# A change to a kernel

A Trainium2 kernel in Tile. Each change is traced through the code before it is run; then its result is given, and at the end why.

## The inputs

From the reference program:

~~~python
D_MODEL = 1024
BATCH = 1
SEQ = 512
DEPTH = 2
N_MIXERS = 3
HEAD_DIM = 64
EPS = 1e-6
NEG_INF = -1e30
A_HEADS = D_MODEL // HEAD_DIM
A_WINDOWS = (128, 512, 2048)
A_DILATIONS = (1, 4, 16)
A_GROUPS = len(A_WINDOWS)
ROPE_THETA = 500000.0
ROPE_DIMS = HEAD_DIM // 4
B_CONV_WIDTH = 3
C_Q_HEADS = D_MODEL // HEAD_DIM
C_KV_HEADS = 4
C_THETA = 10000.0
Q_BLOCK = 128
GRID_W = 64
D_FF = 4 * D_MODEL
N_A = len(range(0, DEPTH, N_MIXERS))
N_B = len(range(1, DEPTH, N_MIXERS))
N_C = len(range(2, DEPTH, N_MIXERS))
kernel_name = "hybrid_dilated_conv_axial_gqa_encoder"
_drawn_inputs = setup_inputs
def setup_inputs(seed: int = 0) -> dict:
    key = jax.random.key(seed)
    ks = jax.random.split(key, 20)
    D, Dh = D_MODEL, HEAD_DIM
    nrm = lambda k, shape, fan_in: jax.random.normal(k, shape, jnp.float32) * (fan_in ** -0.5)
    gain = lambda k, shape: 1.0 + 0.02 * jax.random.normal(k, shape, jnp.float32)
    c_cols = (C_Q_HEADS + 2 * C_KV_HEADS) * Dh
    return {
        "x": jax.random.normal(ks[0], (BATCH, SEQ, D), jnp.float32),
        "norm1": gain(ks[1], (DEPTH, D)),
        "norm2": gain(ks[2], (DEPTH, D)),
        "a_wqkv": nrm(ks[3], (N_A, D, A_GROUPS * 3 * D), D),
        "a_q_gain": gain(ks[4], (N_A, A_GROUPS, Dh)),
        "a_k_gain": gain(ks[5], (N_A, A_GROUPS, Dh)),
        "a_wo": nrm(ks[6], (N_A, D, D), D),
        "b_win": nrm(ks[7], (N_B, D, 3 * D), D),
        "b_conv": nrm(ks[8], (N_B, B_CONV_WIDTH, D), B_CONV_WIDTH),
        "b_wout": nrm(ks[9], (N_B, D, D), D),
        "c_wqkv": nrm(ks[10], (N_C, D, c_cols), D),
        "c_q_gain": gain(ks[11], (N_C, Dh)),
        "c_k_gain": gain(ks[12], (N_C, Dh)),
        "c_wo": nrm(ks[13], (N_C, D, D), D),
        "mlp_w1": nrm(ks[14], (DEPTH, D, D_FF), D),
        "mlp_w2": nrm(ks[15], (DEPTH, D_FF, D), D_FF),
    }
def setup_inputs(seed=0):
    import zlib
    import numpy as np
    out = dict(_drawn_inputs(seed))
    spreads = {}
    factors = {'norm1': 2.676, 'a_q_gain': 8.0, 'a_k_gain': 8.0, 'norm2': 3.435}
    for name, (base, spread) in spreads.items():
        noise = np.random.default_rng([zlib.crc32(name.encode()), seed]).standard_normal(out[name].shape)
        drawn = base * np.exp(spread * noise) if base else spread * noise
        out[name] = __import__('jax').numpy.asarray(drawn.astype(out[name].dtype))
    for name, factor in factors.items():
        out[name] = (out[name] * factor).astype(out[name].dtype)
    return out
~~~

## The kernel

This version passes the check below. Parts that the changes do not touch are left out, as marked.

~~~python
import heapq
from contextlib import ExitStack
import numpy as np
import concourse.bass as bass
import concourse.tile as tile
from concourse import mybir
from concourse._compat import with_exitstack
from concourse.masks import make_identity
F32 = mybir.dt.float32
R32 = mybir.dt.float32r
I32 = mybir.dt.int32
AF = mybir.ActivationFunctionType
ALU = mybir.AluOpType
AX = mybir.AxisListType
PSUM = bass.MemoryType.PSUM
DRAM = bass.MemoryType.DRAM
S = 512
D = 1024
FF = 4096
KT = D // 128
EPS = 1e-6
NEG = -1e30
NPAIR = 8
_C2M = (np.arange(128) + 112) % 128
_KEYC = (32 * np.arange(4)[:, None] + 16 + 16 * (np.arange(128) // 64) + np.arange(128) % 16) % 128
_KEYR = np.arange(128) // 16 % 4
def _constants():
# ... lines 28 to 35 left out
    p = np.arange(128)
    for n, b in enumerate((0, 1, 3)):
        tq = 4 * _C2M[32 * b + p % 32] + p // 32
        tk = np.concatenate([4 * _C2M[_KEYC[j]] + _KEYR for j in ((b - 1, b) if b else (0, 3))])
        m0[:, n] = np.where(np.abs(tq[:, None] - tk[None, :]) <= 64, 0.0, NEG)
    m12 = np.zeros((128, 2, 128), np.float32)
    dm = _C2M[:, None] - _C2M[None, :]
    m12[:, 0] = np.where(np.abs(dm) <= 64, 0.0, NEG)
    m12[:, 1] = np.where(dm % 4 == 0, 0.0, NEG)
    return {"rope": rope.reshape(128, 4, 32), "m0": m0, "m12": m12.reshape(128, 256)}
_P = dict(sqA=0.2, rsA=0.8, mulA=1.8, dmA=0.3, TA=5.2, dT=0.4, sqB=0.2, rsB=0.65, mulB=1.2, dmB=0.2, TB=3.4, S0=0.4, dS=1.0,
          S12=4.4, dS12=0.6, E=(6.6, 8.2), dE=0.2, dN=0.08, P=(9.8, 12.6), dP=0.6, lP=1.2, qA=0, qB=0, pA=2, pB=2, pN=0, vA=0, vB=0)
PLACES = [
    _P, _P, _P, _P,
    dict(sqA=0.1, rsA=0.8, mulA=1.2, dmA=0.3, TA=3.2, dT=0.3, sqB=0.2, rsB=0.65, mulB=1.2, dmB=0.2, TB=2.8, S0=1.6,
         dS=0.56, S12=3.7, dS12=0.37, E=(5.0, 5.38), dE=0.02, dN=0.04, P=(7.0, 8.54), dP=0.4, lP=0.69, qA=0, qB=0, pA=2,
         pB=1, pN=6, vA=0, vB=0),
]
@with_exitstack
def trunk_kernel(ctx, tc, x, norm1, norm2, wqkv, qgain, kgain, wo, win, conv, wout, w1, w2, c_rope, c_m0, c_m12, out):
    nc = tc.nc
    pe, act, dve, pool, sync = nc.tensor, nc.scalar, nc.vector, nc.gpsimd, nc.sync
    ctx.enter_context(tc.manual_schedule())
    def ptile(p, shape, dt, name, **kw):
        return p.tile(shape, dt, name=name, **kw)
    def f32(ap):
        return ap.bitcast(F32)
    blocks, loads = [], []
    tasks = []
    count, clock, now = [0], [0.0], [0.0]
    def at(pos, fn):
        count[0] += 1
        heapq.heappush(tasks, (pos, count[0], fn))
    def after(d, fn):
        at(now[0] + d, fn)
    const = ctx.enter_context(tc.tile_pool(name="const", bufs=1))
    wp = ctx.enter_context(tc.tile_pool(name="wp", bufs=1))
    dram = ctx.enter_context(tc.tile_pool(name="dram", bufs=1, space=DRAM))
    stacks = {}
    def open_pool(key, side="left", **kw):
        es = stacks.setdefault(key, ExitStack())
        return es.enter_context(tc.tile_pool(name=f"{key}{len(stacks)}", side=side, reuse_waits="tile", **kw))
    def close_pool(key):
        stacks.pop(key).close()
    def add_unit(cols, load, stat_mov, nb, alloc, width, done, begin=None, kblocks=((0, 1), (2, 3), (4, 5), (6, 7))):
        unit = {}
        ks = [k for b in kblocks for k in b]
        for i, blk in enumerate(kblocks):
            def emit(ws, blk=blk):
                if blk[0] == ks[0]:
                    if begin:
                        begin()
                    unit["ps"] = [alloc(n) for n in range(nb)]
                ops = []
                for n in range(nb):
                    for kt, (wh, wl) in zip(blk, ws):
                        prs = stat_mov(kt, wh, wl, n)
                        for q, (a, b) in enumerate(prs):
                            def mm(n=n, a=a, b=b, st=(kt == ks[0] and q == 0), sp=(kt == ks[-1] and q == len(prs) - 1)):
                                pe.matmul(unit["ps"][n][:, :width], a, b, start=st, stop=sp)
                                if sp:
                                    done(n, unit["ps"][n])
                            ops.append(mm)
                return ops
            size = len(blk) * nb * width / 2048.0
            blocks.append(dict(first=len(loads), n=len(blk), emit=emit, start=clock[0], size=size))
            clock[0] += size
            for kt in blk:
                loads.append((cols, lambda raw, kt=kt: load(raw, kt)))
    ident = ptile(const, [128, 128], F32, "ident")
    cols = ptile(const, [128, 64], F32, "cols")
    ones = ptile(const, [128, 128], R32, "ones")
    small = ptile(const, [128, 24], F32, "small")
    rcol, epsq, ss0 = (small[:, 4 * i:4 * i + 4] for i in range(3))
    G1, G2, CW, QG, KG = 0, 16, 32, 56, 59
    def rsqrt(y, v, ti, t):
# ... lines 112 to 114 left out
        for _ in range(3):
            dve.tensor_mul(t, y, y)
            dve.scalar_tensor_tensor(t, t, -0.5, v, op0=ALU.mult, op1=ALU.mult)
            dve.scalar_tensor_tensor(y, t, 1.5, y, op0=ALU.add, op1=ALU.mult)
    oTp = open_pool("oT", side="right", bufs=1)
    oT = [ptile(oTp, [128, S], F32, f"oT{p}") for p in range(NPAIR)]
    hgp = open_pool("hgA", side="right", bufs=1)
    hgA = [(ptile(hgp, [128, S], R32, f"hgh{k}"), ptile(hgp, [128, S], R32, f"hgl{k}")) for k in range(KT)]
    ab = open_pool("attn", bufs=1)
    tabA = ptile(ab, [128, 2, 4, 4, 2, 16], F32, "tabA")
    tabB = ptile(ab, [128, 2, 4, 2, 2, 16], F32, "tabB")
    msk0 = ptile(ab, [128, 3, 256], F32, "msk0")
    msk12 = ptile(ab, [128, 256], F32, "msk12")
    rawA = [ptile(ab, [128, 4, 128], F32, f"rawA{r}") for r in range(4)]
    rawB = [ptile(ab, [128, 2, 128], F32, f"rawB{r}") for r in range(4)]
    stA = ptile(ab, [128, 5, 32], F32, "stA")
    stB = ptile(ab, [128, 5, 16], F32, "stB")
    qk = {}
    for nm, w in (("q0", 512), ("k0", 512), ("q1", 512), ("q2", 512), ("k1", 1024), ("k2", 1024)):
        qk[nm] = (ptile(ab, [128, w], R32, nm + "h"), ptile(ab, [128, w], R32, nm + "l"))
    v0 = ptile(ab, [128, 4, 4, 128], R32, "v0")
    sm0 = ptile(ab, [128, 2, 4, 256], F32, "sm0")
    sm12 = ptile(ab, [128, 2, 4, 256], F32, "sm12")
    mxs = ptile(ab, [128, 2, 8, 8], F32, "mxs")
    psG = open_pool("psG", side="right", space=PSUM, bufs=4)
    psT = open_pool("psT", space=PSUM, bufs=3)
    psO = open_pool("psO", space=PSUM, bufs=1)
    xs = dram.tile([KT, 128, S], F32, name="xs")
    v0d = [dram.tile([4, 144, 512], F32, name=f"v0d{i}") for i in range(NPAIR // 2)]
    xr = x[0].rearrange("(m r) d -> m r d", r=4)
    outr = out[0].rearrange("(m r) d -> m r d", r=4)
    wq5 = wqkv[0].rearrange("k (g w n) -> k g w n", g=3, w=3)
    xt = sm0.rearrange("p a b c -> p (a b) c").rearrange("p (h r) c -> p h r c", h=2)
    def xblk(r, kt):
        return xtile[kt // 4][:, r, 128 * (kt % 4):128 * (kt % 4) + 128]
    xtile = [sm0.rearrange("p h b c -> p (h b c)").rearrange("p (r c) -> p r c", r=4),
             sm12.rearrange("p h b c -> p (h b c)").rearrange("p (r c) -> p r c", r=4)]
    def load_x(lo, hi):
        dst = xtile[lo // 512][:, :, lo % 512:lo % 512 + hi - lo]
        sync.dma_start(dst[16:128], xr[0:112, :, lo:hi])
        sync.dma_start(dst[0:16], xr[112:128, :, lo:hi])
    def setup():
        vec = ptile(ab, [16, 128], F32, "vec", tag="tmpO")
        act.dma_start(vec, norm1.rearrange("l (k c) -> (l k) c", c=128))
        load_x(0, 128)
        load_to(1)
# ... lines 161 to 167 left out
        make_identity(nc, ident)
        act.activation(small[:, 12:13], ident[:, 0:1], AF.Exp)
        warm = ptile(psT, [128, 512], F32, "st")
        for i in range(12):
            pe.transpose(warm[:, 128 * (i % 4):128 * (i % 4) + 128], ident, ident)
        pv = ptile(psT, [128, 512], F32, "st")
        pe.transpose(pv[:, :16], vec, ident[:16, :16])
        dve.tensor_copy(cols[:, :16], pv[:, :16])
    def setup2():
        box["v"] = vec = ptile(ab, [64, 128], F32, "vec2", tag="tmpO")
        sync.dma_start(vec[0:16], norm2.rearrange("l (k c) -> (l k) c", c=128))
        sync.dma_start(vec[16:40], conv[0].rearrange("w (k c) -> (w k) c", c=128))
        for h in range(2):
            sync.dma_start(vec[40:43, 64 * h:64 * h + 64], qgain[0])
            sync.dma_start(vec[43:46, 64 * h:64 * h + 64], kgain[0])
        box["gb"] = gb = ptile(ab, [128, 2, 3, 16], F32, "gb", tag="tmpR1", bufs=2)
        box["rope"] = ptile(ab, [128, 4, 32], F32, "rope", tag="tmpR2", bufs=2)
        sync.dma_start(gb[:, 0], qgain[0, :, 0:16].partition_broadcast(128))
        sync.dma_start(gb[:, 1], kgain[0, :, 0:16].partition_broadcast(128))
        sync.dma_start(box["rope"], c_rope)
        sync.dma_start(msk0, c_m0)
        sync.dma_start(msk12, c_m12)
    def tables(ty):
        gb, rope = box["gb"], box["rope"]
        dst, w = (tabA, ty) if ty < 4 else (tabB, ty - 4)
        g = gb[:, ty % 2, ty // 2]
        for h in range(2):
            for a in range(2):
                s = slice(8 * a, 8 * a + 8)
                o = slice(8 * (1 - a), 8 * (1 - a) + 8)
                dve.tensor_mul(dst[:, 0, :, w, h, s], rope[:, :, s], g[:, None, s].to_broadcast([128, 4, 8]))
                dve.tensor_mul(dst[:, 1, :, w, h, s], rope[:, :, 16 + 8 * a:24 + 8 * a],
                               g[:, None, o].to_broadcast([128, 4, 8]))
    def gain_cols():
        pv = ptile(psT, [128, 512], F32, "st")
        pe.transpose(pv[:, :46], box["v"][:46, :], ident[:46, :46])
        dve.tensor_copy(cols[:, 16:62], pv[:, :46])
        for b in (0, 64):
            dve.memset(cols[b:b + 16, QG:QG + 6], 1.0)
        dve.tensor_scalar_mul(cols[:, QG:QG + 3], cols[:, QG:QG + 3], 0.125)
    def zeros(nm, i):
        v = f32(qk[nm][i]).rearrange("p (r h c) -> p r h c", r=4, h=2)
        dve.memset(v[0:64, :, 1], 0.0)
        dve.memset(v[64:128, :, 0], 0.0)
    box = {}
    def x_squares(r, hf):
        sq = ptile(ab, [128, 512], F32, f"sqx{r}{hf}", tag="sq", bufs=2)
        act.activation(sq, xtile[hf][:, r], AF.Square, accum_out=mxs[:, hf, 0, r:r + 1])
    def x_stats():
        dve.tensor_add(ss0, mxs[:, 0, 0, 0:4], mxs[:, 1, 0, 0:4])
        v, ti, t = (mxs[:, 0, 1 + i, 0:4] for i in range(3))
        dve.tensor_scalar(out=v, in0=ss0, scalar1=1.0 / D, scalar2=EPS, op0=ALU.mult, op1=ALU.add)
        dve.tensor_scalar_mul(epsq, v, EPS)
        rsqrt(rcol, v, ti, t)
    def split(hi, lo, src, scale=None, eng=None):
        if scale is None:
            act.copy(hi, src)
            (eng or dve).tensor_sub(lo, src, f32(hi))
        else:
            act.activation(hi, src, AF.Copy, scale=scale)
            dve.scalar_tensor_tensor(lo, src, scale, f32(hi), op0=ALU.mult, op1=ALU.subtract)
    def xT_fill(kt):
        ps = ptile(psT, [128, 512], F32, "st")
        for r in range(4):
            pe.transpose(ps[:, 128 * r:128 * r + 128], xblk(r, kt), ident)
        hi, lo = hgA[kt]
        g = cols[:, G1 + kt:G1 + kt + 1]
        st = ptile(ab, [128, S], F32, f"xst{kt}", tag=f"pt{kt % 3}l")
        act.activation(hi, ps, AF.Copy, scale=g)
        act.copy(st, ps)
        dve.scalar_tensor_tensor(lo, st, g, f32(hi), op0=ALU.mult, op1=ALU.subtract)
        sync.dma_start(xs[kt], st)
    st = [dict() for _ in range(NPAIR)]
    def place(p):
        return PLACES[min(p, 1 + (p + 1) % 2) if p < 6 else p - 3]
    def evacA(p):
        def f(r, ps):
            need("TA", p - 1, 4)
            (dve.tensor_copy if place(p)["vA"] >> r & 1 else act.copy)(rawA[r].rearrange("p a b -> p (a b)"), ps)
            mark("evA", p)
        return f
    def evacQ2(p):
        def f(r, ps):
            need("TB", p - 1, 2)
            (dve.tensor_copy if place(p)["vB"] >> r & 1 else act.copy)(rawB[r].rearrange("p a b -> p (a b)"), ps[:, 0:256])
            mark("evB", p)
        return f
    def evacV(p, c0):
        def f(r, ps):
            if r == 0:
                st[p]["v"] = ptile(vp, [128, 4, 2, 128], R32, "vh"), ptile(vp, [128, 4, 2, 128], R32, "vl")
            split(*(t[:, r].rearrange("p a b -> p (a b)") for t in st[p]["v"]), ps[:, c0:c0 + 256], rcol[:, r:r + 1])
            mark("evV", p)
        return f
    def evacB(p):
        def f(r, ps):
            evacQ2(p)(r, ps)
            evacV(p, 256)(r, ps)
        return f
    def evacC(m):
        def f(r, ps):
            t = ptile(ab, [128, 4, 2, 64], R32, f"v0s{r}", tag="tmpV", bufs=2)
            split(t[:, :, 0], t[:, :, 1], ps[:, 0:256].rearrange("p (h d) -> p h d", h=4), rcol[:, r:r + 1])
            t = f32(t).rearrange("p h s d -> p (h s d)")
            sync.dma_start(v0d[m][r, 0:128], t)
            sync.dma_start(v0d[m][r, 128:144], t[0:16])
            if r == 3:
                after(0.5, load_v0)
        def load_v0():
            need("PV", 2 * m - 1, 8)
            mark("v0", m)
            for a in range(2):
                for r in range(4):
                    sync.dma_start(f32(v0)[64 * a + 16 * r:64 * a + 16 * r + 16].rearrange("p j h c -> p j (h c)"),
                                   v0d[m][r, 16 + 16 * a:144].rearrange("(j c) n -> c j n", c=16)[:, 0:8 - a:2])
        return f
    def norm_sq(raw, stt, ng, r, on_pool):
        n = 64 * ng
        sq = ptile(ab, [128, 512], F32, "sqq", tag="sq", bufs=2)
        v = raw[r].rearrange("p a b -> p (a b)")
        if on_pool:
            pool.tensor_mul(sq[:, :n], v, v)
        else:
            act.activation(sq[:, :n], v, AF.Square)
        dve.tensor_reduce(stt[:, 0, ng * r:ng * r + ng], sq[:, :n].rearrange("p (a b) -> p a b", b=64), op=ALU.add, axis=AX.X)
    def norm_rs(stt, ng):
        dve.scalar_tensor_tensor(stt[:, 1].rearrange("p (r a) -> p r a", r=4), stt[:, 0].rearrange("p (r a) -> p r a", r=4),
                                 1.0 / 64, epsq[:, :, None].to_broadcast([128, 4, ng]), op0=ALU.mult, op1=ALU.add)
        rsqrt(stt[:, 2], stt[:, 1], stt[:, 3], stt[:, 4])
    def norm_mul(raw, stt, ng, tab, r, eng):
        v = raw[r].rearrange("p a (h d) -> p (a h) d", d=64)
        dve.tensor_mul(v, v, stt[:, 2, ng * r:ng * r + ng, None].to_broadcast([128, ng, 64]))
        rot = v[:, :, 0:16]
        t1 = ptile(ab, [128, 8, 16], F32, "tmpR1", bufs=2)
        t2 = ptile(ab, [128, 8, 16], F32, "tmpR2", bufs=2)
        tb = tab.rearrange("p s r w h d -> p s r (w h) d")
        eng.tensor_mul(t1[:, :ng], rot, tb[:, 0, r])
        eng.tensor_mul(t2[:, :ng, 0:8], v[:, :, 8:16], tb[:, 1, r, :, 0:8])
        eng.tensor_mul(t2[:, :ng, 8:16], v[:, :, 0:8], tb[:, 1, r, :, 8:16])
        eng.tensor_add(rot, t1[:, :ng], t2[:, :ng])
    def qk_fill(raw, w, nm, ty):
        ps = ptile(psT, [128, 512], F32, "st")
        for r in range(4):
            o = ps[:, 128 * r:128 * r + 128]
            if nm[1] == "0":
                n = 32 if nm[0] == "q" else 16
                o = ps.rearrange("p (b r c) -> p r b c", r=4, c=n)[:, r]
            pe.transpose(o, raw[r][:, w, :], ident)
        hi, lo = qk[nm]
        g = cols[:, QG + ty // 2 + 3 * (ty % 2):QG + ty // 2 + 3 * (ty % 2) + 1]
        if nm[0] == "q":
            split(hi, lo, ps, g)
        elif nm == "k0":
            for d0, s0, n in ((0, 64, 448), (448, 0, 64)):
                split(hi[:, d0:d0 + n], lo[:, d0:d0 + n], ps[:, s0:s0 + n], g)
        else:
            for h in range(2):
                pp = slice(64 * h, 64 * h + 64)
                pv = ps[pp].rearrange("p (r c) -> p r c", r=4)
                hv, lv = (t[pp].rearrange("p (r h c) -> p r h c", r=4, h=2)[:, :, h] for t in (hi, lo))
                split(hv, lv, pv, g[pp])
    def q0v(t, h, b):
        return t[64 * h:64 * h + 64, 128 * b:128 * b + 128]
    def k0v(t, h, b):
        if b:
            return t[64 * h:64 * h + 64, 128 * (b - 1):128 * (b + 1)]
        return t[64 * h:64 * h + 64].rearrange("p (j c) -> p j c", j=4)[:, 0:4:3]
    def mx(i):
        return mxs[:, :, i].rearrange("p a b -> p (a b)")[:, 0:8] if False else mxs[:, 0, i]
    MX0, MX0S, M12, MN, DEN0, DEN12, DEN0S, RD = range(8)
    def swap(dst, src, hs=slice(0, 2)):
        d = dst.rearrange("p (h b) -> p h b", h=2)[:, hs]
        s = src.rearrange("p (h b) -> p h b", h=2)[:, hs]
        dve.tensor_copy(d, s)
        for a in range(4):
            for b in range(4):
                if a != b:
                    dve.tensor_copy(d[32 * b:32 * b + 32, :, a], s[32 * a:32 * a + 32, :, b])
    def S0(bp):
        ps = [ptile(psT, [128, 512], F32, "st") for _ in range(2)]
        (qh, ql), (kh, kl) = qk["q0"], qk["k0"]
        for b2 in range(2):
            b = 2 * bp + b2
            for q, (a, k) in enumerate(((qh, kh), (qh, kl), (ql, kh))):
                for h in range(2):
                    pe.matmul(ps[h][:, 256 * b2:256 * b2 + 256], q0v(a, h, b), k0v(k, h, b), start=(q == 0), stop=(q == 2))
        for h in range(2):
            for b2 in range(2):
                b = 2 * bp + b2
                dve.tensor_tensor_reduce(out=sm0[:, h, b], in0=ps[h][:, 256 * b2:256 * b2 + 256],
                                         in1=msk0[:, (0, 1, 1, 2)[b]], scale=1.0, scalar=-3.0e38, op0=ALU.add, op1=ALU.max,
                                         accum_out=mx(MX0)[:, 4 * h + b:4 * h + b + 1])
    def S12(r):
        ps = ptile(psT, [128, 512], F32, "st")
        pv = ps.rearrange("p (h g c) -> p h g c", h=2, g=2)
        for g in range(2):
            (qh, ql), (kh, kl) = qk[f"q{g + 1}"], qk[f"k{g + 1}"]
            for q, (a, k) in enumerate(((qh, kh), (qh, kl), (ql, kh))):
                pe.matmul(pv[:, :, g], a[:, 128 * r:128 * r + 128], k[:, 256 * r:256 * r + 256], start=(q == 0), stop=(q == 2))
        for h in range(2):
            c = slice(4 * h + r, 4 * h + r + 1)
            dve.tensor_tensor_reduce(out=sm12[:, h, r], in0=ps[:, 256 * h:256 * h + 256], in1=msk12, scale=1.0,
                                     scalar=mx(MX0S)[:, c], op0=ALU.add, op1=ALU.max, accum_out=mx(M12)[:, c])
    def smax1():
        dve.tensor_scalar_mul(mx(M12), mx(M12), -1.0)
        swap(mx(MN), mx(M12))
    def exps(g, h, b):
        t, m, d = ((sm0, MN, DEN0), (sm12, M12, DEN12))[g]
        c = slice(4 * h + b, 4 * h + b + 1)
        act.activation(t[:, h, b], t[:, h, b], AF.Exp, bias=mx(m)[:, c], accum_out=mx(d)[:, c])
# ... lines 378 to 384 left out
    def pnorm(g, h, b, on_pool):
        t, d = ((sm0, DEN0S), (sm12, RD))[g]
        r = mx(d)[:, 4 * h + b:4 * h + b + 1]
        if on_pool:
            pool.tensor_scalar(out=t[:, h, b], in0=t[:, h, b], scalar1=r, scalar2=1.0, op0=ALU.mult, op1=ALU.mult)
        else:
            dve.tensor_scalar_mul(t[:, h, b], t[:, h, b], r)
    def PT(p, h, i):
        ps = ptile(psT, [128, 512], F32, "st")
        for n in range(4):
            if i < 2:
                j = 2 * i + n // 2
                b, half = (((0, 0), (1, 0)), ((1, 1), (2, 0)), ((2, 1), (3, 0)), ((0, 1), (3, 1)))[j][n % 2]
                src = sm0[:, h, b, 128 * half:128 * half + 128]
            else:
                src = sm12[:, h, n, 128 * (i - 2):128 * (i - 2) + 128]
            pe.transpose(ps[:, 128 * n:128 * n + 128], src, ident)
        k = ptc[0] % 3
        ptc[0] += 1
        hi, lo = ptile(ab, [128, 512], R32, "pth", tag=f"pt{k}h"), ptile(ab, [128, 512], R32, "ptl", tag=f"pt{k}l")
        split(hi, lo, ps)
        st[p]["pt", h, i] = (hi, lo)
    ptc = [0]
    def PV(p, h, i):
        hi, lo = st[p].pop(("pt", h, i))
        if i == 0:
            st[p]["o"] = ptile(psO, [128, 512], F32, "o")
        o = st[p]["o"]
        if i < 2:
            for j in (2 * i, 2 * i + 1):
                ov = o.rearrange("p (r b c) -> p b r c", r=4, c=32)
                ov = ov[:, j:j + 2] if j < 3 else ov[:, 0:4:3]
                stat = v0[:, j, 2 * (p % 2) + h]
                for q, t in enumerate((hi, lo)):
                    pe.matmul(ov, stat, t[:, 256 * (j % 2):256 * (j % 2) + 256], start=(j == 0 and q == 0), stop=False,
                              skip_group_check=True)
        else:
            vh, vl = st[p]["v"]
            for r in range(4):
                c = slice(128 * r, 128 * r + 128)
                for q, (a, t) in enumerate(((vh, hi), (vh, lo), (vl, hi))):
                    pe.matmul(o[0:64, c], a[:, r, i - 2, 64 * h:64 * h + 64], t[:, c], start=False,
                              stop=(i == 3 and r == 3 and q == 2), skip_group_check=True)
        if i == 3:
            t1 = ptile(ab, [64, 512], F32, "tmpO")
            act.copy(t1, o[64:128])
            dve.tensor_add(oT[p][64 * h:64 * h + 64], o[0:64], t1)
    vp = open_pool("vp", bufs=2)
    def load_cols(*parts):
        def f(raw, kt):
            for fn, view in parts:
                sync.dma_start(view(raw), fn(slice(128 * kt, 128 * kt + 128)))
        return f
    def ldA(p):
        def f(raw, kt):
            ks = slice(128 * kt, 128 * kt + 128)
            for g in range(2):
                sync.dma_start(raw[:, 256 * g:256 * g + 256].rearrange("p (w c) -> p w c", w=2),
                               wq5[ks, g, 0:2, 128 * p:128 * p + 128])
        return f
    def ldQ2(p):
        def f(raw, kt):
            ks = slice(128 * kt, 128 * kt + 128)
            sync.dma_start(raw[:, 0:256].rearrange("p (w c) -> p w c", w=2), wq5[ks, 2, 0:2, 128 * p:128 * p + 128])
        return f
    def ldV(p, c0):
        def f(raw, kt):
            ks = slice(128 * kt, 128 * kt + 128)
            sync.dma_start(raw[:, c0:c0 + 256].rearrange("p (g c) -> p g c", g=2), wq5[ks, 1:3, 2, 128 * p:128 * p + 128])
        return f
    def ldB(p):
        def f(raw, kt):
            ldQ2(p)(raw, kt)
            ldV(p, 256)(raw, kt)
        return f
    def ldC(m):
        def f(raw, kt):
            sync.dma_start(raw[:, 0:256], wq5[128 * kt:128 * kt + 128, 0, 2, 256 * m:256 * m + 256])
        return f
    def ps_g(n):
        return ptile(psG, [128, 512], F32, "g")
    def sm_stream(N):
        def f(kt, wh, wl, r):
            hh, hl = (t[:, 128 * r:128 * r + 128] for t in hgA[kt])
            return (hh, wh[:, :N]), (hh, wl[:, :N]), (hl, wh[:, :N])
        return f
    seen = {}
    def mark(name, p):
        seen[name, p] = seen.get((name, p), 0) + 1
    def need(name, p, n):
        assert p < 0 or seen.get((name, p), 0) >= n, f"{name} of pair {p}: {seen.get((name, p), 0)} of {n} issued"
    def attn_tasks(p, tA, tB, c):
        tS = max(tA, tB)
        def put(pos, name, fn, *needs):
            def go():
                for n in needs:
                    need(*n)
                fn()
                mark(name, p)
            at(pos, go)
        for r in range(4):
            put(tA + c["sqA"] + 0.25 * r, "sqA", lambda r=r: norm_sq(rawA, stA, 8, r, r < c["qA"]), ("evA", p, 4))
        put(tA + c["sqA"] + c["rsA"], "rsA", lambda: norm_rs(stA, 8), ("sqA", p, 4))
        for r in range(4):
            put(tA + c["mulA"] + c["dmA"] * r, "mulA", lambda r=r: norm_mul(rawA, stA, 8, tabA, r, pool if r < c["pA"] else dve), ("rsA", p, 1))
        for i, nm in enumerate(("q0", "k0", "q1", "k1")):
            put(tA + c["TA"] + c["dT"] * i, "TA", lambda i=i, nm=nm: qk_fill(rawA, i, nm, i), ("mulA", p, 4),
                ("S0", p - 1, 2), ("S12", p - 1, 4))
        for r in range(4):
            put(tB + c["sqB"] + 0.2 * r, "sqB", lambda r=r: norm_sq(rawB, stB, 4, r, r < c["qB"]), ("evB", p, 4))
        put(tB + c["sqB"] + c["rsB"], "rsB", lambda: norm_rs(stB, 4), ("sqB", p, 4))
        for r in range(4):
            put(tB + c["mulB"] + c["dmB"] * r, "mulB", lambda r=r: norm_mul(rawB, stB, 4, tabB, r, pool if r < c["pB"] else dve), ("rsB", p, 1))
        for i, nm in enumerate(("q2", "k2")):
            put(tB + c["TB"] + c["dT"] * i, "TB", lambda i=i, nm=nm: qk_fill(rawB, i, nm, 4 + i), ("mulB", p, 4),
                ("S12", p - 1, 4))
        for i in range(2):
            put(tS + c["S0"] + c["dS"] * i, "S0", lambda i=i: S0(i), ("TA", p, 4), ("PT", p - 1, 8))
        put(tS + c["S0"] + c["dS"] + 0.1, "X0", lambda: swap(mx(MX0S), mx(MX0)), ("S0", p, 2))
        for r in range(4):
            put(tS + c["S12"] + c["dS12"] * r, "S12", lambda r=r: S12(r), ("TB", p, 2), ("X0", p, 1))
        put(tS + c["S12"] + 3 * c["dS12"] + 0.1, "X12", smax1, ("S12", p, 4))
        for h in range(2):
            s = tS + c["E"][h]
            for n in range(8):
                put(s + c["dE"] * n, f"E{h}", lambda h=h, n=n: exps(1 - n // 4, h, n % 4), ("X12", p, 1))
            s += c["dE"] * 8
            put(s, f"Y{h}", lambda h=h: smax2(h), (f"E{h}", p, 8))
            for n in range(8):
                put(s + 0.05 + c["dN"] * n, f"N{h}", lambda h=h, n=n: pnorm(n // 4, h, n % 4, n >= 8 - c["pN"]), (f"Y{h}", p, 1))
            for n in range(4):
                s = tS + c["P"][h] + c["dP"] * n
                put(s, "PT", lambda h=h, n=n: PT(p, h, n), (f"N{h}", p, 4 + 4 * (n > 1)))
                put(s + c["lP"], "PV", lambda h=h, n=n: PV(p, h, n), ("PT", p, 8) if 4 * h + n == 7 else ("evV", p, 4),
                    ("v0", p // 2, 1))
    K1 = tuple((k,) for k in range(KT))
    K2 = tuple((k, k + 1) for k in range(0, KT, 2))
    at(-1.0, setup)
    for kt in range(KT):
        at(kt - 0.9 if kt else -0.95, lambda kt=kt: xT_fill(kt))
    at(1.5, setup2)
    for i in range(6):
        at(4.0 + 0.4 * i, lambda i=i: tables(i))
    at(5.2, gain_cols)
    for i in range(4):
        at(9.0 + 0.7 * i, lambda i=i: zeros(("k1", "k2")[i // 2], i % 2))
    at(7.0, lambda: dve.memset(f32(ones), 1.0))
    for i in range(8):
        at(3.7 + 0.4 * i, lambda i=i: x_squares(i % 4, i // 4))
    at(7.2, x_stats)
    tA, tB = {}, {}
    for p in range(NPAIR - 1):
        add_unit(512, ldA(p), sm_stream(512), 4, ps_g, 512, evacA(p), kblocks=K1 if p == 0 else K2)
        tA[p] = clock[0]
        add_unit(512, ldB(p), sm_stream(512), 4, ps_g, 512, evacB(p))
        tB[p] = clock[0]
        if p % 2 == 0:
            add_unit(256, ldC(p // 2), sm_stream(256), 4, ps_g, 256, evacC(p // 2))
    p = NPAIR - 1
    add_unit(512, ldA(p), sm_stream(512), 4, ps_g, 512, evacA(p))
    tA[p] = clock[0]
    add_unit(256, ldQ2(p), sm_stream(256), 4, ps_g, 256, evacQ2(p))
    tB[p] = clock[0]
    add_unit(256, ldV(p, 0), sm_stream(256), 4, ps_g, 256, evacV(p, 0))
    tV = clock[0]
    for p in range(NPAIR):
        attn_tasks(p, tA[p], tB[p], place(p))
    state = {}
    def open_trunk():
        hp = open_pool("trunk", bufs=1)
        state["hT"] = [ptile(hp, [128, S], F32, f"hT{k}") for k in range(KT)]
        state["hg"] = [(ptile(hp, [128, S], R32, f"hgBh{k}"), ptile(hp, [128, S], R32, f"hgBl{k}")) for k in range(KT)]
        state["sqa"] = ptile(hp, [128, S], F32, "sqa")
        state["R"] = ptile(hp, [128, S], F32, "R")
        state["hp"] = hp
        state["tp"] = open_pool("trunk", bufs=2)
        for k in range(KT):
            sync.dma_start(state["hT"][k], xs[k])
    def new_h(n, gcol):
        h = state["hT"][n]
# ... lines 565 to 567 left out
        def squares():
            if n == 0:
                state["sq0"] = sq
            else:
                dve.tensor_add(state["sqa"], state["sq0"] if n == 1 else state["sqa"], sq)
        after(0.25, lambda: act.activation(hi, h, AF.Copy, scale=g))
        after(0.5, lambda: dve.scalar_tensor_tensor(lo, h, g, f32(hi), op0=ALU.mult, op1=ALU.subtract))
        after(0.6, lambda: act.activation(sq, h, AF.Square))
        after(0.9, squares)
    def sums(pool_fn):
        hi = ptile(state["tp"], [128, S], R32, "sgh", tag="sgh", bufs=1)
        lo = ptile(state["tp"], [128, S], R32, "sgl", tag="sgl", bufs=1)
        split(hi, lo, state["sqa"])
        def mmf():
# ... lines 582 to 588 left out
    def add_sums(t0):
        box = {}
        at(t0, lambda: box.update(f=sums(ps_m)))
        at(t0 + 0.8, lambda: box["f"]())
    def ld_plain(w, c0, n=512):
        def f(raw, kt):
            sync.dma_start(raw[:, :n], w[128 * kt:128 * kt + 128, c0:c0 + n])
        return f
    def sm_T(acts):
        def f(kt, wh, wl, n):
            ah, al = acts(kt)
            a, b = (t[:, 128 * n:128 * n + 128] for t in (wh, wl))
            return (a, ah), (a, al), (b, ah)
        return f
    def wo_done(half):
        def f(n, ps):
            if half == 0 and n == 0:
                for k in ("vp", "attn"):
                    close_pool(k)
                open_trunk()
            h = state["hT"][4 * half + n]
            dve.tensor_add(h, ps, h)
            new_h(4 * half + n, G2)
            if half == 1 and n == 3:
                for k in ("hgA", "oT", "psM0", "psG"):
                    close_pool(k)
                state["psM"] = open_pool("psM", space=PSUM, bufs=8)
# ... lines 616 to 622 left out
    def ps_m(n):
        return ptile(state["psM"], [128, 512], F32, "g")
    def split_o(k):
        need("PV", k, 8)
        split(*hgA[k], oT[k])
# ... lines 628 to 630 left out
    add_unit(512, ld_plain(wo[0], 0), sm_o, 4, ps_g, 512, wo_done(0), kblocks=((0, 1), (2, 3), (4, 5), (6,), (7,)))
# ... lines 632 to 642 left out
            def f(n, ps):
                zr = ptile(state["tp"], [128, S], F32, "zr")
                zz = ptile(state["tp"], [128, S], F32, "zz")
                hi, lo = state["z"][(u // 2) % 2][4 * (u % 2) + n]
                dve.scalar_tensor_tensor(zr, ps, 0.0, state["R"], op0=ALU.max, op1=ALU.mult)
                after(0.4, lambda: act.activation(zz, zr, AF.Square))
                after(0.6, lambda: act.copy(hi, zz))
                after(0.9, lambda: dve.tensor_sub(lo, zz, f32(hi)))
            return f
        def u1(u):
            add_unit(512, ld_plain(w1[layer], 512 * u), hgm, 4, ps_m, 512, u1_done(u),
                     begin=open_mlp if (u == 0 and layer == 0) else None)
        def u2_done(c, half):
            def f(n, ps):
                a = state["acc"][:, 4 * half + n] if not last else \
                    state["acc"].rearrange("p (r f) c -> p r f c", r=4)[:, n, half]
                if c == 0:
                    act.copy(a, ps)
                elif c < 3:
                    dve.tensor_add(a, ps, a)
                elif not last:
                    dve.tensor_add(state["hT"][4 * half + n], ps, a)
                    new_h(4 * half + n, g_next)
                else:
                    o = ptile(state["tp"], [128, S], F32, "zr")
                    dve.tensor_add(o, ps, a)
                    sync.dma_start(outr[0:112, n, 512 * half:512 * half + 512], o[16:128])
                    act.dma_start(outr[112:128, n, 512 * half:512 * half + 512], o[0:16])
# ... lines 671 to 674 left out
                def sm(kt, wh, wl, r):
                    zh, zl = (t[:, 128 * r:128 * r + 128] for t in zt(kt))
                    return (zh, wh), (zh, wl), (zl, wh)
# ... lines 678 to 695 left out
                def base(n=n):
                    a = state["acc"][:, n]
                    dve.tensor_add(a, a, state["hT"][n])
# ... lines 699 to 712 left out
    def open_gy():
        state["gy"] = state["z"][0]
        state["R2"] = ptile(state["hp"], [128, S], F32, "R2")
    def conv_done(j):
        box = {}
        def f(n, ps):
            tp = state["tp"]
            if j == 0 and n == 0:
                dve.tensor_mul(state["R2"], state["R"], state["R"])
            w = [cols[:, CW + 8 * k + j:CW + 8 * k + j + 1] for k in range(3)]
            if n == 0:
                box["c"] = ptile(tp, [128, S], F32, "zr")
                act.copy(box["c"], ps)
            elif n == 1:
                c = box["c"]
                u = box["u"] = ptile(tp, [128, S], F32, "zz")
                y = box["y"] = ptile(tp, [128, S], F32, "sqh")
                def taps():
                    for k, o0, i0, m in ((0, 128, 0, 384), (0, 1, 384, 15), (0, 17, 400, 111), (0, 0, 511, 1),
                                         (2, 0, 128, 384), (2, 384, 1, 15), (2, 400, 17, 111), (2, 511, 0, 1)):
                        dve.scalar_tensor_tensor(y[:, o0:o0 + m], u[:, i0:i0 + m], w[k], y[:, o0:o0 + m],
                                                 op0=ALU.mult, op1=ALU.add)
                dve.tensor_mul(c, c, ps)
                dve.tensor_mul(u, c, state["R2"])
                after(0.5, lambda: act.activation(y, u, AF.Copy, scale=w[1]))
                after(0.8, taps)
            else:
                y = box["y"]
                hi, lo = state["gy"][j]
                after(1.0, lambda: dve.tensor_mul(y, y, ps))
                after(1.4, lambda: act.copy(hi, y))
                after(1.7, lambda: dve.tensor_sub(lo, y, f32(hi)))
        return f
    def ld_conv(j):
        v = win[0].rearrange("k (s n) -> k s n", s=3)
        def f(raw, kt):
            ks = slice(128 * kt, 128 * kt + 128)
            rv = raw[:, 0:384].rearrange("p (s c) -> p s c", s=3)
            sync.dma_start(rv[:, 0:2], v[ks, 1:3, 128 * j:128 * j + 128])
            sync.dma_start(rv[:, 2], v[ks, 0, 128 * j:128 * j + 128])
# ... lines 753 to 758 left out
        def f(n, ps):
            h = state["hT"][4 * half + n]
            t = ptile(state["tp"], [128, S], F32, "zr")
            dve.tensor_mul(t, ps, state["R"])
            dve.tensor_add(h, h, t)
            new_h(4 * half + n, G2 + 8)
# ... lines 765 to 768 left out
    def run_tasks(pos):
        now[0] = pos
        while tasks and tasks[0][0] <= pos:
            heapq.heappop(tasks)[2]()
    raws, ready = {}, {}
    nload, nprep = [0], [0]
    NRAW, NW = 4, 6
# ... lines 776 to 810 left out
_INS = ["x", "norm1", "norm2", "a_wqkv", "a_q_gain", "a_k_gain", "a_wo", "b_win", "b_conv", "b_wout", "mlp_w1", "mlp_w2"]
def kernel(**inputs):
# ... lines 813 to 818 left out
    for name, a in given.items():
        arrays[f"in_{name}"] = a
        args.append(nc.dram_tensor(f"in_{name}", a.shape, mybir.dt.from_np(a.dtype), kind="ExternalInput").ap())
    out = nc.dram_tensor("out_0", (1, S, D), F32, kind="ExternalOutput").ap()
# ... lines 823 to 827 left out
~~~

## The check

Each version is built for the chip and then run in the instruction-level simulator with its race detector on. The run must end, and the outputs must be finite and agree with the reference within bounds. A version can fail by a data race, a semaphore race, a deadlock, NaN or inf, wrong values, a read of memory that it has not written, or a refusal by the build. The simulator fills memory that was never written with NaN and refuses most reads of bytes that still belong to an earlier tile. Tile gives a tile its slot at its first write; tiles of one tag take their slots in the order in which the code first writes them, while other ready work may be reordered; a deadlock over slots is found when the kernel is built.

## Change 1, to the kernel above

~~~diff
--- before.py
+++ after.py
@@ -46,10 +46,15 @@
 _P = dict(sqA=0.2, rsA=0.8, mulA=1.8, dmA=0.3, TA=5.2, dT=0.4, sqB=0.2, rsB=0.65, mulB=1.2, dmB=0.2, TB=3.4, S0=0.4, dS=1.0,
           S12=4.4, dS12=0.6, E=(6.6, 8.2), dE=0.2, dN=0.08, P=(9.8, 12.6), dP=0.6, lP=1.2, qA=0, qB=0, pA=2, pB=2, pN=0, vA=0, vB=0)
 PLACES = [
-    _P, _P, _P, _P,
-    dict(sqA=0.1, rsA=0.8, mulA=1.2, dmA=0.3, TA=3.2, dT=0.3, sqB=0.2, rsB=0.65, mulB=1.2, dmB=0.2, TB=2.8, S0=1.6,
-         dS=0.56, S12=3.7, dS12=0.37, E=(5.0, 5.38), dE=0.02, dN=0.04, P=(7.0, 8.54), dP=0.4, lP=0.69, qA=0, qB=0, pA=2,
-         pB=1, pN=6, vA=0, vB=0),
+    dict(sqA=0.2, rsA=0.8, mulA=1.5, dmA=0.3, TA=4.3, dT=0.3, sqB=0.2, rsB=0.8, mulB=1.5, dmB=0.3, TB=4.3, S0=0.4, dS=1.0,
+         S12=6.0, dS12=0.4, E=(7.8, 9.4), dE=0.1, dN=0.06, P=(10.8, 14.2), dP=0.6, lP=1.4, qA=0, qB=0, pA=2, pB=2, pN=8,
+         vA=0, vB=0),
+    dict(sqA=0.2, rsA=0.8, mulA=1.5, dmA=0.3, TA=4.3, dT=0.3, sqB=0.2, rsB=0.8, mulB=1.5, dmB=0.3, TB=4.3, S0=0.4, dS=1.0,
+         S12=6.0, dS12=0.4, E=(7.8, 9.4), dE=0.1, dN=0.06, P=(10.8, 14.2), dP=0.6, lP=1.4, qA=0, qB=0, pA=2, pB=2, pN=8,
+         vA=0, vB=0),
+    dict(sqA=0.1, rsA=0.8, mulA=1.2, dmA=0.3, TA=4.2, dT=0.3, sqB=0.1, rsB=0.8, mulB=1.2, dmB=0.3, TB=3.4, S0=1.5, dS=0.6,
+         S12=5.0, dS12=0.3, E=(6.5, 7.2), dE=0.05, dN=0.05, P=(8.6, 10.4), dP=0.4, lP=0.9, qA=0, qB=0, pA=2, pB=2, pN=8,
+         vA=0, vB=0),
 ]
 @with_exitstack
 def trunk_kernel(ctx, tc, x, norm1, norm2, wqkv, qgain, kgain, wo, win, conv, wout, w1, w2, c_rope, c_m0, c_m12, out):
@@ -121,18 +126,15 @@
     hgp = open_pool("hgA", side="right", bufs=1)
     hgA = [(ptile(hgp, [128, S], R32, f"hgh{k}"), ptile(hgp, [128, S], R32, f"hgl{k}")) for k in range(KT)]
     ab = open_pool("attn", bufs=1)
-    tabA = ptile(ab, [128, 2, 4, 4, 2, 16], F32, "tabA")
-    tabB = ptile(ab, [128, 2, 4, 2, 2, 16], F32, "tabB")
+    tabA, tabB = (ptile(ab, [128, 2, 4, 3, 2, 16], F32, f"tab{i}") for i in "AB")
     msk0 = ptile(ab, [128, 3, 256], F32, "msk0")
     msk12 = ptile(ab, [128, 256], F32, "msk12")
-    rawA = [ptile(ab, [128, 4, 128], F32, f"rawA{r}") for r in range(4)]
-    rawB = [ptile(ab, [128, 2, 128], F32, f"rawB{r}") for r in range(4)]
-    stA = ptile(ab, [128, 5, 32], F32, "stA")
-    stB = ptile(ab, [128, 5, 16], F32, "stB")
+    rawA = [ptile(ab, [128, 3, 128], F32, f"rawA{r}") for r in range(4)]
+    rawB = [ptile(ab, [128, 3, 128], F32, f"rawB{r}") for r in range(4)]
+    stA, stB = (ptile(ab, [128, 5, 24], F32, f"st{i}") for i in "AB")
     qk = {}
     for nm, w in (("q0", 512), ("k0", 512), ("q1", 512), ("q2", 512), ("k1", 1024), ("k2", 1024)):
         qk[nm] = (ptile(ab, [128, w], R32, nm + "h"), ptile(ab, [128, w], R32, nm + "l"))
-    v0 = ptile(ab, [128, 4, 4, 128], R32, "v0")
     sm0 = ptile(ab, [128, 2, 4, 256], F32, "sm0")
     sm12 = ptile(ab, [128, 2, 4, 256], F32, "sm12")
     mxs = ptile(ab, [128, 2, 8, 8], F32, "mxs")
@@ -140,7 +142,7 @@
     psT = open_pool("psT", space=PSUM, bufs=3)
     psO = open_pool("psO", space=PSUM, bufs=1)
     xs = dram.tile([KT, 128, S], F32, name="xs")
-    v0d = [dram.tile([4, 144, 512], F32, name=f"v0d{i}") for i in range(NPAIR // 2)]
+    v0d = [dram.tile([4, 128, 2, 2, 64], F32, name=f"v0d{i}") for i in range(NPAIR)]
     xr = x[0].rearrange("(m r) d -> m r d", r=4)
     outr = out[0].rearrange("(m r) d -> m r d", r=4)
     wq5 = wqkv[0].rearrange("k (g w n) -> k g w n", g=3, w=3)
@@ -189,7 +191,7 @@
         sync.dma_start(msk12, c_m12)
     def tables(ty):
         gb, rope = box["gb"], box["rope"]
-        dst, w = (tabA, ty) if ty < 4 else (tabB, ty - 4)
+        dst, w = (tabA, ty) if ty < 3 else (tabB, ty - 3)
         g = gb[:, ty % 2, ty // 2]
         for h in range(2):
             for a in range(2):
@@ -239,47 +241,38 @@
         sync.dma_start(xs[kt], st)
     st = [dict() for _ in range(NPAIR)]
     def place(p):
-        return PLACES[min(p, 1 + (p + 1) % 2) if p < 6 else p - 3]
+        return PLACES[(p > 0) + (p == NPAIR - 1)]
     def evacA(p):
         def f(r, ps):
-            need("TA", p - 1, 4)
-            (dve.tensor_copy if place(p)["vA"] >> r & 1 else act.copy)(rawA[r].rearrange("p a b -> p (a b)"), ps)
+            need("TA", p - 1, 3)
+            (dve.tensor_copy if place(p)["vA"] >> r & 1 else act.copy)(rawA[r].rearrange("p a b -> p (a b)"), ps[:, 0:384])
             mark("evA", p)
         return f
-    def evacQ2(p):
+    def evacB(p):
         def f(r, ps):
-            need("TB", p - 1, 2)
-            (dve.tensor_copy if place(p)["vB"] >> r & 1 else act.copy)(rawB[r].rearrange("p a b -> p (a b)"), ps[:, 0:256])
+            need("TB", p - 1, 3)
+            (dve.tensor_copy if place(p)["vB"] >> r & 1 else act.copy)(rawB[r].rearrange("p a b -> p (a b)"), ps[:, 0:384])
             mark("evB", p)
         return f
-    def evacV(p, c0):
+    def evacV(p):
         def f(r, ps):
             if r == 0:
-                st[p]["v"] = ptile(vp, [128, 4, 2, 128], R32, "vh"), ptile(vp, [128, 4, 2, 128], R32, "vl")
-            split(*(t[:, r].rearrange("p a b -> p (a b)") for t in st[p]["v"]), ps[:, c0:c0 + 256], rcol[:, r:r + 1])
+                st[p]["v"] = ptile(vp, [128, 4, 3, 128], R32, "vh"), ptile(vp, [128, 4, 3, 128], R32, "vl")
+            split(*(t[:, r].rearrange("p a b -> p (a b)") for t in st[p]["v"]), ps[:, 0:384], rcol[:, r:r + 1])
             mark("evV", p)
-        return f
-    def evacB(p):
-        def f(r, ps):
-            evacQ2(p)(r, ps)
-            evacV(p, 256)(r, ps)
-        return f
-    def evacC(m):
-        def f(r, ps):
-            t = ptile(ab, [128, 4, 2, 64], R32, f"v0s{r}", tag="tmpV", bufs=2)
-            split(t[:, :, 0], t[:, :, 1], ps[:, 0:256].rearrange("p (h d) -> p h d", h=4), rcol[:, r:r + 1])
-            t = f32(t).rearrange("p h s d -> p (h s d)")
-            sync.dma_start(v0d[m][r, 0:128], t)
-            sync.dma_start(v0d[m][r, 128:144], t[0:16])
             if r == 3:
-                after(0.5, load_v0)
-        def load_v0():
-            need("PV", 2 * m - 1, 8)
-            mark("v0", m)
-            for a in range(2):
-                for r in range(4):
-                    sync.dma_start(f32(v0)[64 * a + 16 * r:64 * a + 16 * r + 16].rearrange("p j h c -> p j (h c)"),
-                                   v0d[m][r, 16 + 16 * a:144].rearrange("(j c) n -> c j n", c=16)[:, 0:8 - a:2])
+                after(0.4, move_v0)
+        def move_v0():
+            v0 = st[p]["v0"] = ptile(vp, [128, 4, 2, 128], R32, "v0")
+            for i, t in enumerate(st[p]["v"]):
+                for h in range(2):
+                    sync.dma_start(v0d[p][:, :, h, i].rearrange("r c d -> c r d"), f32(t)[:, :, 0, 64 * h:64 * h + 64])
+            for j in range(4):
+                for a in range(2):
+                    c = (32 * j + 16 + 16 * a) % 128
+                    sync.dma_start(f32(v0)[64 * a:64 * a + 64, j].rearrange("p h c -> p (h c)"),
+                                   v0d[p][:, c:c + 16].rearrange("r c h s d -> r c (h s d)"))
+            mark("v0", p)
         return f
     def norm_sq(raw, stt, ng, r, on_pool):
         n = 64 * ng
@@ -414,7 +407,7 @@
             for j in (2 * i, 2 * i + 1):
                 ov = o.rearrange("p (r b c) -> p b r c", r=4, c=32)
                 ov = ov[:, j:j + 2] if j < 3 else ov[:, 0:4:3]
-                stat = v0[:, j, 2 * (p % 2) + h]
+                stat = st[p]["v0"][:, j, h]
                 for q, t in enumerate((hi, lo)):
                     pe.matmul(ov, stat, t[:, 256 * (j % 2):256 * (j % 2) + 256], start=(j == 0 and q == 0), stop=False,
                               skip_group_check=True)
@@ -423,7 +416,7 @@
             for r in range(4):
                 c = slice(128 * r, 128 * r + 128)
                 for q, (a, t) in enumerate(((vh, hi), (vh, lo), (vl, hi))):
-                    pe.matmul(o[0:64, c], a[:, r, i - 2, 64 * h:64 * h + 64], t[:, c], start=False,
+                    pe.matmul(o[0:64, c], a[:, r, i - 1, 64 * h:64 * h + 64], t[:, c], start=False,
                               stop=(i == 3 and r == 3 and q == 2), skip_group_check=True)
         if i == 3:
             t1 = ptile(ab, [64, 512], F32, "tmpO")
@@ -435,31 +428,13 @@
             for fn, view in parts:
                 sync.dma_start(view(raw), fn(slice(128 * kt, 128 * kt + 128)))
         return f
-    def ldA(p):
+    def ld_qkv(p, *parts):
         def f(raw, kt):
-            ks = slice(128 * kt, 128 * kt + 128)
-            for g in range(2):
-                sync.dma_start(raw[:, 256 * g:256 * g + 256].rearrange("p (w c) -> p w c", w=2),
-                               wq5[ks, g, 0:2, 128 * p:128 * p + 128])
-        return f
-    def ldQ2(p):
-        def f(raw, kt):
-            ks = slice(128 * kt, 128 * kt + 128)
-            sync.dma_start(raw[:, 0:256].rearrange("p (w c) -> p w c", w=2), wq5[ks, 2, 0:2, 128 * p:128 * p + 128])
-        return f
-    def ldV(p, c0):
-        def f(raw, kt):
-            ks = slice(128 * kt, 128 * kt + 128)
-            sync.dma_start(raw[:, c0:c0 + 256].rearrange("p (g c) -> p g c", g=2), wq5[ks, 1:3, 2, 128 * p:128 * p + 128])
-        return f
-    def ldB(p):
-        def f(raw, kt):
-            ldQ2(p)(raw, kt)
-            ldV(p, 256)(raw, kt)
-        return f
-    def ldC(m):
-        def f(raw, kt):
-            sync.dma_start(raw[:, 0:256], wq5[128 * kt:128 * kt + 128, 0, 2, 256 * m:256 * m + 256])
+            for at0, g, w in parts:
+                src = wq5[128 * kt:128 * kt + 128, g, w, 128 * p:128 * p + 128]
+                n = src.shape[1] if len(src.shape) == 3 else 1
+                dst = raw[:, 128 * at0:128 * (at0 + n)]
+                sync.dma_start(dst.rearrange("p (n c) -> p n c", n=n) if n > 1 else dst, src)
         return f
     def ps_g(n):
         return ptile(psG, [128, 512], F32, "g")
@@ -474,7 +449,7 @@
     def need(name, p, n):
         assert p < 0 or seen.get((name, p), 0) >= n, f"{name} of pair {p}: {seen.get((name, p), 0)} of {n} issued"
     def attn_tasks(p, tA, tB, c):
-        tS = max(tA, tB)
+        tS = tB
         def put(pos, name, fn, *needs):
             def go():
                 for n in needs:
@@ -483,26 +458,26 @@
                 mark(name, p)
             at(pos, go)
         for r in range(4):
-            put(tA + c["sqA"] + 0.25 * r, "sqA", lambda r=r: norm_sq(rawA, stA, 8, r, r < c["qA"]), ("evA", p, 4))
-        put(tA + c["sqA"] + c["rsA"], "rsA", lambda: norm_rs(stA, 8), ("sqA", p, 4))
+            put(tA + c["sqA"] + 0.25 * r, "sqA", lambda r=r: norm_sq(rawA, stA, 6, r, r < c["qA"]), ("evA", p, 4))
+        put(tA + c["sqA"] + c["rsA"], "rsA", lambda: norm_rs(stA, 6), ("sqA", p, 4))
         for r in range(4):
-            put(tA + c["mulA"] + c["dmA"] * r, "mulA", lambda r=r: norm_mul(rawA, stA, 8, tabA, r, pool if r < c["pA"] else dve), ("rsA", p, 1))
-        for i, nm in enumerate(("q0", "k0", "q1", "k1")):
+            put(tA + c["mulA"] + c["dmA"] * r, "mulA", lambda r=r: norm_mul(rawA, stA, 6, tabA, r, pool if r < c["pA"] else dve), ("rsA", p, 1))
+        for i, nm in enumerate(("q0", "k0", "q1")):
             put(tA + c["TA"] + c["dT"] * i, "TA", lambda i=i, nm=nm: qk_fill(rawA, i, nm, i), ("mulA", p, 4),
                 ("S0", p - 1, 2), ("S12", p - 1, 4))
         for r in range(4):
-            put(tB + c["sqB"] + 0.2 * r, "sqB", lambda r=r: norm_sq(rawB, stB, 4, r, r < c["qB"]), ("evB", p, 4))
-        put(tB + c["sqB"] + c["rsB"], "rsB", lambda: norm_rs(stB, 4), ("sqB", p, 4))
+            put(tB + c["sqB"] + 0.25 * r, "sqB", lambda r=r: norm_sq(rawB, stB, 6, r, r < c["qB"]), ("evB", p, 4))
+        put(tB + c["sqB"] + c["rsB"], "rsB", lambda: norm_rs(stB, 6), ("sqB", p, 4))
         for r in range(4):
-            put(tB + c["mulB"] + c["dmB"] * r, "mulB", lambda r=r: norm_mul(rawB, stB, 4, tabB, r, pool if r < c["pB"] else dve), ("rsB", p, 1))
-        for i, nm in enumerate(("q2", "k2")):
-            put(tB + c["TB"] + c["dT"] * i, "TB", lambda i=i, nm=nm: qk_fill(rawB, i, nm, 4 + i), ("mulB", p, 4),
+            put(tB + c["mulB"] + c["dmB"] * r, "mulB", lambda r=r: norm_mul(rawB, stB, 6, tabB, r, pool if r < c["pB"] else dve), ("rsB", p, 1))
+        for i, nm in enumerate(("k1", "q2", "k2")):
+            put(tB + c["TB"] + c["dT"] * i, "TB", lambda i=i, nm=nm: qk_fill(rawB, i, nm, 3 + i), ("mulB", p, 4),
                 ("S12", p - 1, 4))
         for i in range(2):
-            put(tS + c["S0"] + c["dS"] * i, "S0", lambda i=i: S0(i), ("TA", p, 4), ("PT", p - 1, 8))
+            put(tS + c["S0"] + c["dS"] * i, "S0", lambda i=i: S0(i), ("TA", p, 3), ("PT", p - 1, 8))
         put(tS + c["S0"] + c["dS"] + 0.1, "X0", lambda: swap(mx(MX0S), mx(MX0)), ("S0", p, 2))
         for r in range(4):
-            put(tS + c["S12"] + c["dS12"] * r, "S12", lambda r=r: S12(r), ("TB", p, 2), ("X0", p, 1))
+            put(tS + c["S12"] + c["dS12"] * r, "S12", lambda r=r: S12(r), ("TB", p, 3), ("X0", p, 1))
         put(tS + c["S12"] + 3 * c["dS12"] + 0.1, "X12", smax1, ("S12", p, 4))
         for h in range(2):
             s = tS + c["E"][h]
@@ -516,12 +491,12 @@
                 s = tS + c["P"][h] + c["dP"] * n
                 put(s, "PT", lambda h=h, n=n: PT(p, h, n), (f"N{h}", p, 4 + 4 * (n > 1)))
                 put(s + c["lP"], "PV", lambda h=h, n=n: PV(p, h, n), ("PT", p, 8) if 4 * h + n == 7 else ("evV", p, 4),
-                    ("v0", p // 2, 1))
+                    ("v0", p, 1))
     K1 = tuple((k,) for k in range(KT))
     K2 = tuple((k, k + 1) for k in range(0, KT, 2))
     at(-1.0, setup)
     for kt in range(KT):
-        at(kt - 0.9 if kt else -0.95, lambda kt=kt: xT_fill(kt))
+        at(0.75 * kt - 0.7 if kt else -0.95, lambda kt=kt: xT_fill(kt))
     at(1.5, setup2)
     for i in range(6):
         at(4.0 + 0.4 * i, lambda i=i: tables(i))
@@ -530,23 +505,16 @@
         at(9.0 + 0.7 * i, lambda i=i: zeros(("k1", "k2")[i // 2], i % 2))
     at(7.0, lambda: dve.memset(f32(ones), 1.0))
     for i in range(8):
-        at(3.7 + 0.4 * i, lambda i=i: x_squares(i % 4, i // 4))
-    at(7.2, x_stats)
+        at(2.9 + 0.3 * i, lambda i=i: x_squares(i % 4, i // 4))
+    at(6.2, x_stats)
     tA, tB = {}, {}
-    for p in range(NPAIR - 1):
-        add_unit(512, ldA(p), sm_stream(512), 4, ps_g, 512, evacA(p), kblocks=K1 if p == 0 else K2)
+    for p in range(NPAIR):
+        add_unit(384, ld_qkv(p, (0, 0, slice(0, 2)), (2, 1, 0)), sm_stream(384), 4, ps_g, 384, evacA(p),
+                 kblocks=K1 if p == 0 else K2)
         tA[p] = clock[0]
-        add_unit(512, ldB(p), sm_stream(512), 4, ps_g, 512, evacB(p))
+        add_unit(384, ld_qkv(p, (0, 1, 1), (1, 2, slice(0, 2))), sm_stream(384), 4, ps_g, 384, evacB(p))
         tB[p] = clock[0]
-        if p % 2 == 0:
-            add_unit(256, ldC(p // 2), sm_stream(256), 4, ps_g, 256, evacC(p // 2))
-    p = NPAIR - 1
-    add_unit(512, ldA(p), sm_stream(512), 4, ps_g, 512, evacA(p))
-    tA[p] = clock[0]
-    add_unit(256, ldQ2(p), sm_stream(256), 4, ps_g, 256, evacQ2(p))
-    tB[p] = clock[0]
-    add_unit(256, ldV(p, 0), sm_stream(256), 4, ps_g, 256, evacV(p, 0))
-    tV = clock[0]
+        add_unit(384, ld_qkv(p, (0, slice(0, 3), 2)), sm_stream(384), 4, ps_g, 384, evacV(p))
     for p in range(NPAIR):
         attn_tasks(p, tA[p], tB[p], place(p))
     state = {}
~~~

### Trace

1. Hunks, in order.
   - `PLACES`: three literal dicts replace `_P` ×4 plus one; `pN=8` in all.
   - Tiles: `tabA`/`tabB` hold 3 columns each, `rawA`/`rawB` are [128,3,128], `stA`/`stB` are [128,5,24]. The persistent `v0` is dropped, and `v0d` becomes 8 DRAM tiles [4,128,2,2,64].
   - `tables` splits at 3.
   - `place`, `evacA`, `evacB`, `evacV` are rewritten; `evacC`/`load_v0` become `move_v0` with a per-pair `v0` in pool `vp`.
   - `PV` reads `st[p]["v0"][:, j, h]` and group `i - 1`.
   - The loaders become `ld_qkv`.
   - `attn_tasks`: `tS = tB`, 6 groups per half, `k1` moves to TB.
   - `xT_fill`, `x_squares` and `x_stats` positions move earlier.
   - Units: three of width 384 per pair; `tV` is removed.

2. Do the columns land where the readers look? A loads `(0, 0, slice(0, 2))`, giving q0,k0 in raw 0:256, and `(2, 1, 0)`, a 2-D [128,128] source, giving q1 in 256:384. B loads k1 in 0:128 and q2,k2 in 128:384. V loads the three groups' v as [128,3,128]. `qk_fill` takes A columns 0,1,2 with ty 0,1,2 and B columns 0,1,2 with ty 3,4,5. For ty=3 (k1), `gb[:, 1, 1]` is the k gain of group 1, written to tabB column 0; its gain column is QG+1+3. All match.

3. Norm shapes. `norm_sq` with ng=6: n=384, 6 sums into `stt[:, 0, 6r:6r+6]`; r=3 ends at 24. `norm_rs` splits 24 as (4,6). `norm_mul`: v is [128,6,64], tab `(w h)` is 6, and t1 and t2 have 8 rows of which 6 are used. No overrun.

4. Does the v0 layout match the mask's key order? `_KEYC` is (32j+16+16a+c')%128 and `_KEYR` is p//16%4. `move_v0` uses `c = (32 * j + 16 + 16 * a) % 128`, and partition 64a+16r+c' receives `v0d[p][r, c+c']`. For j=0,a=0 c=16; j=1,a=1 c=64; j=3,a=1 c=128%128=0, so no slice crosses 128 and the 16-row tail copy is not needed. The free order is (h s d), so `v0[:, j, h]` has hi in 0:64 and lo in 64:128, as the sum of `o[0:64]` and `o[64:128]` requires. The eight (j,a) writes cover the whole tile.

5. Are those DMAs legal? The store pairs [128,4,64] with [128,4,64]. The load pairs [64,256] with [4,16,256]: equal element counts, destination partitions in dim 0 only. The Trainium skill objects to an SBUF pattern that steps partitions in a later dim; here the extra dim is on the DRAM side, so it does not apply. Whether the builder insists on identical shapes is not shown by the printed lines; this stays a small open risk.

6. DRAM ordering: are the v0d reads after the writes? The skill says that two DMAs on one queue are not ordered by it, so a completion wait is required. `v0d` is a Tile-managed tile with tracked accesses, all issued in write-then-read order, and each pair has its own tile. The wait is generated; closed.

7. PV groups. `vh` is [128,4,3,128]; i=2 reads group 1, i=3 reads group 2. `evacV` writes all three from `ps[:, 0:384]` with `rcol`. `x_stats` sits at 6.2, the first evacV near 18. Good.

8. Positions and every `need`. One kt costs 4·384/2048=0.75, a unit 6, a pair 18: tA=18p+6, tB=18p+12, V ends at 18p+18.
   - First trip, p=0: xT_fill(kt) at 0.75kt-0.7 precedes block 0.75kt; kt=7 is 4.55 against 5.25. Tables end at 6.0, gain_cols 5.2, rsA at 7.0 after x_stats 6.2. `zeros` ends at 11.1, before TB at 16.3. S0 first overwrites sm0 at 12.4, after x_squares ends at 5.0.
   - Middle, p: TA at 18p+10.3..10.9; S12 of p-1 ended at 18p+1.2. S0 at 18p+12.4; PT of p-1 ended at 18p-6+16=18p+10. X0 at tS+1.5 follows S0 at 1.4. TB 4.3..4.9 precedes S12 6.0..7.2; X12 7.3; E0 7.8; N0 ends 9.07; N1 ends 10.67; PT 10.8; PV 12.2, with evV at tS+6 and v0 about 6.4.
   - Last, p=7, tS=138: S0 139.5 (PT of 6 ended at 136), TB ends 142.0, S12 143.0..143.9, X12 144.0, E0 144.5, N1 ends 146.0, PT 146.6..149.6, PV 147.5..150.5; evV at 144, v0 about 144.4.
   All asserts among the printed tasks hold.

9. Slots that could lock. The `pt` rotation of 3: PT h0 n=3 at 12.6 reuses the slot read by PV n=0 at 12.2; PT h1 n=3 at 16.0 reuses the one read at 15.6. For p=7, PT n=3 is at 9.8 and PV n=0 at 9.5; h1 n=3 is at 11.6 and its predecessor's PV at 11.3. `vp` bufs=2: evacV of p+2 is near 18p+53, last PV of p at 18p+29.4. No cycle.

10. The wo phase. The old clock ended at 7·16+4·4+8+4+4=144; the new one at 8·18=144. Block (7,) starts at 151, and PV of pair 7 ends at 150.5 against 150.43 before. The positions of `split_o` are left out; a gap of 0.07 could matter only if one lies between the two. `hgA[k]` is last read by the V unit, whose blocks now end at 139.5, 141, 142.5, 144, none later than the old 141, 142, 143, 144. `tV` has no printed reader; an unseen one would be a NameError, and no verdict can rest on that.

11. Space, in bytes per partition. `vp`: 4·6144+2·4096=32768 (was 16384). `attn` loses v0 8192 and tmpV 4096; raw, tab and st cancel. Net +4096. Sum: oT 16384, hgA 32768, const about 1376. attn: tab 6144, masks 4096, raw 12288, st 960, qk 32768, sm 16384, mxs 512, tmpO 2048, tmpR 2048, sq 4096, pt 12288 = 93632. `wp` allocations are unseen; 4 raws and 6 hi/lo pairs of 2048 would be 32768. The total would be 209696 against about 212992. It fits on that reading, with 3296 left, but not certainly.

12. Engines: `pN=8` puts all pnorm on GpSimd, SBUF operands only, as the skill requires. Three-block output, 384 fp32, stays inside a bank; psG 4, psT 3, psO 1 make 8.

13. Weighing: no printed line gives a fault. The riskiest new access is the per-pair v0 reload through `v0d[p]`, closed by the `c` formula matching `_KEYC` and by tracked DRAM accesses. Residual risks, all build-time, are SBUF space, the DMA shape pair and the unseen lines around `split_o` and `tV`. The forecast is a pass.

Verdict before the run: it passes the check (chance of passing: 80 in 100).

### Result

The version passed the check.

## Why change 1 passed

A near version read memory that it had not written, or went out of bounds:

~~~text
RuntimeError: Attempt to read data for sbuf tensor hgh4_91 (id: 26) accessed memory that's uninitialized
~~~

From that version to this one:

~~~diff
--- before.py
+++ after.py
@@ -497,5 +497,5 @@
     at(-1.0, setup)
     for kt in range(KT):
-        at(kt - 0.9 if kt else -0.95, lambda kt=kt: xT_fill(kt))
+        at(0.75 * kt - 0.7 if kt else -0.95, lambda kt=kt: xT_fill(kt))
     at(1.5, setup2)
     for i in range(6):
~~~

The ordering that decides it is between `xT_fill(kt)`, which writes `hgA[kt]`, and the first A unit, whose `sm_stream` reads it. With `width` 384, a one-kt block has size 1·4·384/2048 = 0.75, so block kt starts at 0.75·kt. `at(0.75 * kt - 0.7 if kt else -0.95, ...)` puts the fill of kt=4 at 2.3 against 3.0, and of kt=7 at 4.55 against 5.25, so the writer is issued first.

The near version kept `kt - 0.9`: kt=3 gives 2.1 against 2.25, but kt=4 gives 3.1 against 3.0, the first fill placed after its block. The message names `hgh4_91`, the hi tile of `hgA[4]`, read uninitialized; that is the first late fill, and the differing line is the only one changed. In the kernel before the change, width 512 made each block 1.0, so kt=4 filled at 3.1 before 4.0.

The rule comes from the code and the message: the tile dependency follows the order in which the code issues accesses, so a read issued before its write has no writer to wait for. The loop that merges `blocks` with `run_tasks` is left out; the message's kt agrees with the positions. A chip run of either version: not run.

The trace in hindsight. The forecast was right. Step 8 decided it: "xT_fill(kt) at 0.75kt-0.7 precedes block 0.75kt", with 4.55 against 5.25 for kt=7. Step 13 ranks the v0 reload as riskiest, while the near version broke at the fill position. The pass settles the doubts on the DMA shape pair in step 5, on `split_o` and `tV` in step 10, and on whether the build finds space in step 11. Steps 10 and 11 rested on left-out lines: the `split_o` positions and the guess of four raws and six hi/lo pairs in `wp`. Step 8 also depends on the unseen loop that orders blocks against tasks.

To carry over. When a unit's width changes in a position-scheduled kernel, recompute each block's start from its size and compare it with the position of every task that fills its operands, for each kt, since a fixed step can fall behind only at a later one.
